# A change to a kernel

A Trainium2 kernel in raw Bass. Each change is traced through the code before it is run; then its result is given, and at the end why.

## The inputs

From the reference program:

~~~python
D_MODEL = 1024
BATCH = 1
SEQ = 512
DEPTH = 2
DEC_BATCH = 8
DEC_SEQ = 8
PAST_LEN = 2048
PAGE_SIZE = 128
HEAD_DIM = 64
MIX_WIDTH = D_MODEL
NSA_HEADS = 8
NSA_KV_HEADS = 2
NSA_GROUP = NSA_HEADS // NSA_KV_HEADS
NSA_WIDTH = NSA_HEADS * HEAD_DIM
KV_W = NSA_KV_HEADS * HEAD_DIM
CONV_CH = MIX_WIDTH - NSA_WIDTH
N_BRANCH = 3
CMP_BLOCK = 32
CMP_STRIDE = 16
CMP_HIDDEN = 128
SEL_BLOCK = 64
N_SELECT = 16
WINDOW = 512
CONV_WIDTH = 31
D_FF = 2816
FFN_CONV_WIDTH = 3
ROPE_THETA = 10000.0
EPS = 1e-6
Q_BLOCK = 128
GATE_COLS = NSA_HEADS * N_BRANCH
IN_COLS = NSA_WIDTH + 6 * KV_W + GATE_COLS + 2 * CONV_CH
kernel_name = "hymba_nsa_conformer_convffn_step"
~~~

The reference program's inputs, by name, type and shape:

~~~text
x_prompt: float32 [1, 512, 1024]
x_sample: float32 [8, 8, 1024]
cache_k_cmp: float32 [2, 160, 128, 2, 64]
cache_v_cmp: float32 [2, 160, 128, 2, 64]
cache_k_slc: float32 [2, 160, 128, 2, 64]
cache_v_slc: float32 [2, 160, 128, 2, 64]
state_k_win: float32 [2, 8, 512, 2, 64]
state_v_win: float32 [2, 8, 512, 2, 64]
state_conv: float32 [2, 8, 30, 512]
state_ffn_conv: float32 [2, 8, 2, 2816]
page_table: int32 [8, 16]
attn_norm: float32 [2, 1024]
w_in: float32 [2, 1024, 2328]
q_norm: float32 [2, 64]
k_norm: float32 [2, 3, 64]
kc_norm: float32 [2, 64]
cmp_pos: float32 [2, 32, 64]
cmp_w1_k: float32 [2, 2048, 128]
cmp_w2_k: float32 [2, 128, 64]
cmp_w1_v: float32 [2, 2048, 128]
cmp_w2_v: float32 [2, 128, 64]
conv_w: float32 [2, 31, 512]
conv_b: float32 [2, 512]
conv_ln_g: float32 [2, 512]
conv_ln_b: float32 [2, 512]
w_out: float32 [2, 1024, 1024]
ffn_norm: float32 [2, 1024]
w_up: float32 [2, 1024, 5632]
ffn_conv_w: float32 [2, 3, 2816]
ffn_conv_b: float32 [2, 2816]
w_down: float32 [2, 2816, 1024]
~~~

## The kernel

This version passes the check below. Parts that the changes do not touch are left out, as marked.

~~~python
from collections import defaultdict
from contextlib import ExitStack
import concourse.bass as bass
import numpy as np
from concourse import mybir
F32 = mybir.dt.float32
BF16 = mybir.dt.bfloat16
I32 = mybir.dt.int32
U32 = mybir.dt.uint32
ALU = mybir.AluOpType
ACT = mybir.ActivationFunctionType
X = mybir.AxisListType.X
ds = bass.ds
P = 128
DM, SEQ, DEPTH, DB, DS, PAST, PAGE = 1024, 512, 2, 8, 8, 2048, 128
HD, NH, NKV, G = 64, 8, 2, 4
CC = 512
DFF = 2816
WIN, CW, FW = 512, 31, 3
# ... lines 20 to 24 left out
NS = DB * DS
NT = SEQ + NS
HN = NT // 2
KD = DM // P
CT = CC // P
FT = DFF // P
# ... lines 31 to 42 left out
XSEG = CW - 1 + DS
XS0 = CW - 1 + SEQ
XW = XS0 + DB * XSEG
FSEG = FW - 1 + DS
FS0 = FW - 1 + SEQ
FWD = FS0 + DB * FSEG
FO_W = FWD - (FW - 1)
# ... lines 50 to 88 left out
def host_layouts(a):
# ... lines 90 to 98 left out
    w_up = a["w_up"].reshape(DEPTH, KD, P, 2, FT, P).transpose(0, 4, 3, 2, 1, 5)
# ... lines 100 to 113 left out
    hist = np.zeros((DEPTH, P, CT, DB, XSEG), f)
# ... lines 115 to 126 left out
def build(nc, I, O):
    ctx = ExitStack()
    with ctx:
# ... lines 130 to 132 left out
        catT = sb("catT", [P, KD, NT])
        XC = sb("XC", [P, CT, XW])
        WR = sb("WR", [P, 4, KD, P])
        rA = sb("rA", [P, KD * NT])
        rB = sb("rB", [P, 2 * FT * P])
        rC = sb("rC", [P, FT * NT])
        rD = sb("rD", [P, 8192])
# ... lines 140 to 167 left out
        ps = ctx.enter_context(nc.psum_tensor("ps", [P, 8, 512], F32))
        PV, FP = par[:, PV0:FP0], par[:, FP0:GN0]
        Gn, kcg, w2 = par[:, GN0:KG0], par[:, KG0:W20], par[:, W20:PARW]
        hT = rA[:, :].rearrange("p (k n) -> p k n", k=KD)
        WD = rB[:, :].rearrange("p (s n) -> p s n", s=2)
        Z = rC[:, 0:5 * QKVC].rearrange("p (t c) -> p t c", t=5)
        o = 5 * QKVC
        QT = rC[:, o:o + G * NT].rearrange("p (g n) -> p g n", g=G)
        o += G * NT
        KT = rC[:, o:o + 2 * NT].rearrange("p (b n) -> p b n", b=2)
        o += 2 * NT
# ... lines 179 to 187 left out
        DG = rD[:, 0:CW * P]
        kvc = [rD[:, 0:4096], rC[:, 0:4096]]
        actT = rC[:, :].rearrange("p (f n) -> p f n", f=FT)
        lowf = catT[0:64, 0:2, :].rearrange("p k n -> p (k n)")[:, 0:NCAND * NCAND]
# ... lines 192 to 196 left out
        S = rA[0:64, 0:2704]
        KwT = [rA[:, 2704:3216], XC[:, 0, CW - 1:XS0]]
        vwin = [rA[:, 3216:3728], XC[:, 1, CW - 1:XS0]]
        VN = [rA[0:DS, 3728:3984], XC[0:DS, 2, CW - 1:CW - 1 + 2 * P]]
        ksT, vsl = rB[:, 0:2048], rB[:, 2048:4096]
        PTS = rB[:, 4096:4096 + 23 * 64].rearrange("p (k n) -> p k n", k=23)
        w1 = [rD[:, 4096 + 2048 * i:6144 + 2048 * i].rearrange("p (j m) -> p j m", j=16) for i in range(2)]
        sq2 = [rD[:, 576 * i:576 * (i + 1)] for i in range(2)]
        nrs = rD[:, 1152:1728]
        gth = [rD[:, 2304 + 576 * i:2880 + 576 * i] for i in range(2)]
        GBf = [rD[:, 594 * i:594 * (i + 1)] for i in range(2)]
# ... lines 208 to 223 stand in the diff
            seen_of = defaultdict(int)
            def count(name, k=1):
                seen_of[name] += k
                return sh[name], seen_of[name]
            return seen_of, count
        def halves(ap):
            return ap.rearrange("p (a n) -> p a n", a=2)
        def flat(ap):
            return ap.rearrange("p a n -> p (a n)")
        block = ctx.enter_context(nc.Block())
        @block.sync
        def _(sp):
            seen_of, count = counter()
            def ring(s, src):
                seen_of["unit_made"] += 1
# ... lines 239 to 244 stand in the diff
                return [sp.value_load(pgs[0:1, b * 16 + g:b * 16 + g + 1], min_val=0, max_val=NPOOL - 1) for g in range(16)]
            def fetch_cmp(l, b, at):
                for g, page in enumerate(at):
                    sp.dma_start(kvc[b % 2][:, 256 * g:256 * (g + 1)],
                                 I["kvc"][l, ds(page, 1)].rearrange("a p e -> (a p) e")).then_inc(sh["kv_in"], 16)
            def fetch_window(l, b):
                q = b % 2
                sp.dma_start(KwT[q], I["kwT"][l, b]).then_inc(sh[f"win_in{q}"], 16)
                sp.dma_start(vwin[q], I["state_v_win"][l, b].rearrange("(p j) h d -> p (j h d)", j=4)).then_inc(sh[f"win_in{q}"], 16)
                sp.dma_start(VN[q][:, 0:P], O["s_v_slc"][l, b].rearrange("s h d -> s (h d)")).then_inc(sh[f"win_in{q}"], 16)
                sp.dma_start(VN[q][:, P:2 * P], O["s_v_win"][l, b, WIN - DS:WIN].rearrange("s h d -> s (h d)")).then_inc(sh[f"win_in{q}"], 16)
            def fetch_keys(l, b, at):
                for g, page in enumerate(at):
                    sp.dma_start(ksT[:, P * g:P * (g + 1)],
                                 I["ksT"][l, ds(page, 1)].rearrange("a p e -> (a p) e")).then_inc(sh["ks_in"], 16)
            def down(l, m):
                sp.dma_start(WD[:, m % 2], I["w_down"][l, m]).then_inc(sh[f"wd_in{m % 2}"], 16)
            for i in range(4):
                sp.dma_start(xT[:, 2 * i:2 * i + 2, :], I["x"][:, 2 * i:2 * i + 2, :]).then_inc(sh[f"x_in{i}"], 16)
            sp.dma_start(pgs[:, :], I["page_table"].rearrange("b m -> (b m)").rearrange("(a n) -> a n", a=1)).then_inc(sh["pages_in"], 16)
            for l in range(DEPTH):
                for s in range(4):
                    ring(s, I["w_glu"][l, s])
                if l:
                    sp.wait_ge(*count("down_made", KD))
# ... lines 270 to 273 left out
                sp.dma_start(rD[:, 4096:8192], I["w1"][l]).then_inc(sh["w1_in"], 16)
                for s in range(4):
                    ring(s, I["w_glu"][l, 4 + s])
                for ch in range(2, NCH):
                    sp.wait_ge(*count("z_made", 5))
                    qkv(l, ch)
                sp.wait_ge(*count("z_made", 10))
                sp.wait_ge(*count("glu_done", CT))
                sp.dma_start(O["uc"][l], XC[:, :, SEQ:XW]).then_inc(sh["uc_out"], 16)
                for s in range(4):
                    ring(s, I["w_out"][l, s])
                sp.wait_ge(sh["pages_in"], 16)
                sp.wait_ge(*count("pe_conv_made"))
                first = pages(0)
                fetch_cmp(l, 0, first)
                fetch_keys(l, 0, first)
                sp.wait_ge(*count("conv_made", CT - 1))
                sp.wait_ge(*count("uc_out", 16))
                if l + 1 < DEPTH:
                    sp.dma_start(XC[:, :, XS0:XW], I["hist"][l + 1].rearrange("p (c n) -> p c n", c=CT)).then_inc(sh["hist_in"], 16)
# ... lines 294 to 300 left out
                for b in range(DB):
                    if b:
                        sp.wait_ge(*count("pv_done"))
                    if b + 1 < DB:
                        fetch_window(l, b + 1)
                        sp.wait_ge(*count("slc_made"))
                        fetch_keys(l, b + 1, later)
                    if b + 2 < DB:
                        later = pages(b + 2)
                        sp.wait_ge(*count("hid_made", 2))
                        fetch_cmp(l, b + 2, later)
# ... lines 312 to 323 stand in the diff
                for m in range(2, KD):
                    sp.wait_ge(sh["down_made"], l * KD + m - 1)
                    down(l, m)
            for k in range(KD):
                sp.wait_ge(sh["x_upd"], (DEPTH * 2 - 1) * KD + k + 1)
                sp.dma_start(O["y"][:, k, :], xT[:, k, :]).then_inc(sh["y_out"], 16)
            sp.wait_ge(sh["y_out"], 16 * KD)
        @block.gpsimd
        def _(pool):
            seen_of, count = counter()
            pool.memset(ones[:, :], 1.0).then_inc(sh["const_ok"], 1)
            pool.memset(nhalf[:, :], -0.5).then_inc(sh["const_ok"], 1)
            pool.memset(flat(QB[:, :, :]), 0.0).then_inc(sh["const_ok"], 1)
            pool.memset(XC[:, :, 0:CW - 1], 0.0).then_inc(sh["const_ok"], 1)
# ... lines 338 to 344 left out
            def gather_values(l, b):
                gather(vsl, I["cache_v_slc"].rearrange("l n (c j) h d -> (l n c) (j h d)", j=CHUNK), chunks(l, b), "vs_in")
# ... lines 347 to 350 left out
            def layer(l):
# ... lines 352 to 355 left out
                pool.wait_ge(*count("z_made", 20))
# ... lines 357 to 372 left out
                if l == 0:
                    for d, s in (("s_k_win", "state_k_win"), ("s_v_win", "state_v_win")):
                        pool.dma_start(O[d].rearrange("l b w h d -> (l b) (w h d)")[:, 0:(WIN - DS) * P],
                                       I[s].rearrange("l b w h d -> (l b) (w h d)")[:, DS * P:WIN * P]).then_inc(sh["bulk_out"], 16)
# ... lines 377 to 382 left out
                pool.wait_ge(*count("h_made", 2 * KD))
# ... lines 384 to 386 left out
                for f in range(FT):
                    pool.wait_ge(*count("gb_ready"))
                    gb = GBf[f % 2]
                    pool.tensor_copy(FS[:, f, 0:2], gb[:, FS0 - 2:FS0])
                    pool.tensor_copy(FS[:, f, 2:18].rearrange("p (b n) -> p b n", b=DB),
                                     gb[:, FS0:FWD].rearrange("p (b n) -> p b n", b=DB)[:, :, FSEG - 2:FSEG]).then_inc(sh["fs_saved"], 1)
                pool.wait_ge(sh["fs_saved"], (l + 1) * FT)
                pool.dma_start(O["ff"][l], flat(FS)).then_inc(sh["ff_out"], 16)
# ... lines 395 to 400 left out
        def _(pe):
            mm, tr = pe.matmul, pe.transpose
            seen_of, count = counter()
            pe.wait_ge(sh["const_ok"], 4)
            def square_sum(k, bank, bufs, n):
                pe.wait_ge(*count("sq_made"))
                for hf in range(2):
                    ins = mm(ps[:, bank + hf, 0:HN], ones[:, :], bufs[k % 2][:, hf * HN:(hf + 1) * HN], start=k == 0, stop=k == n - 1)
                ins.then_inc(sh["sq_summed"], 1)
# ... lines 410 to 417 left out
            def ring_unit(n, rhs, bank, each=None):
                pe.wait_ge(*count(f"wr_in{n % 4}", 16))
                return unit(flat(WR[:, n % 4]), rhs, bank, each=each)
            def glu(l):
                for n in range(2 * CT):
                    if n % 2 == 0 and n >= 4:
                        pe.wait_ge(*count("glu_done"))
                    ring_unit(n, hT, 2 * (n % 4), "h_made" if n == 0 else None).then_inc(sh["unit_made"], 1)
                pe.wait_ge(*count("glu_done", 2))
            def project(l):
                for ch in range(NCH):
                    pe.wait_ge(*count(f"wd_in{ch % 2}", 16))
                    for t, m in TT:
                        if ch:
                            pe.wait_ge(*count("z_kept"))
# ... lines 433 to 435 left out
                        ins.then_inc(sh["z_made"], 1)
# ... lines 437 to 441 left out
                pe.wait_ge(*count("z_kept", 5))
            def convolve(l):
# ... lines 444 to 450 left out
                for c in range(CT):
                    pe.wait_ge(*count("conv_made" if c < CT - 1 else "pe_conv_kept"))
                    for hf in range(2):
                        ins = mm(ps[:, 5 + hf, 0:HN], ones[:, :], catT[:, CT + c, hf * HN:(hf + 1) * HN], start=c == 0, stop=c == CT - 1)
                ins.then_inc(sh["mu_made"], 1)
# ... lines 456 to 481 left out
            def keys_T(nb, bank):
                pe.wait_ge(*count("kn_made"))
                tr(ps[:, bank, 384:384 + nb], KN[0:nb, :], ident[0:nb, 0:nb]).then_inc(sh["kct_made"], 1)
# ... lines 485 to 513 left out
            def prompt(l):
                def scores(u):
# ... lines 516 to 523 left out
                    mm(ps[:, 4, 64 * (u % 2):64 * (u % 2) + NCP], q, KcT[2][hp, 0:NCP], start=True, stop=True).then_inc(sh["sc_made"], 1)
                def turn_p(u):
# ... lines 526 to 528 left out
                    for e, (o, cnt) in enumerate(((0, t + 1), (512, t + 1), (1024, 1))):
                        seen_of["pt_kept"] += 1
                        if seen_of["pt_kept"] > 2:
                            pe.wait_ge(sh["pt_kept"], seen_of["pt_kept"] - 2)
# ... lines 533 to 536 left out
                def weigh(u, base):
# ... lines 538 to 541 left out
                    if seen_of["o_kept"] > 1:
                        pe.wait_ge(sh["o_kept"], seen_of["o_kept"] - 1)
# ... lines 544 to 547 left out
                    mm(out, Vc[2][0:NCP, :], pt[0:NCP, 8, :], start=False, stop=True).then_inc(sh["o_made"], 1)
# ... lines 549 to 559 left out
                pe.wait_ge(sh["o_kept"], seen_of["o_kept"])
            def decode(l):
# ... lines 562 to 566 left out
                for b in range(DB):
# ... lines 568 to 574 left out
                    mm(rows[:, 7, 0:DS], QB[:, b, :], KT[:, 0, new], start=True, stop=True)
                    mm(rows[:, 7, DS:2 * DS], QB[:, b, :], KT[:, 1, new], start=True, stop=True)
                    mm(rows[:, 5, 16:16 + NCS], QB[:, b, :], KcT[b % 2][:, 0:NCS], start=True, stop=True).then_inc(sh["small_made"], 1)
                    pe.wait_ge(*count(f"win_in{b % 2}", 64))
                    mm(rows[:, 6, :], QB[:, b, :], KwT[b % 2], start=True, stop=True).then_inc(sh["win_made"], 1)
                    selected(b, 2)
                    seen_of["s_kept"] += 1
                    if seen_of["s_kept"] > 1:
                        pe.wait_ge(sh["s_kept"], seen_of["s_kept"] - 1)
                    selected(b, 3).then_inc(sh["slc_made"], 1)
                    pe.wait_ge(*count("pc_ready"))
                    mm(ps[0:NCS, 5, 256:320], S[:, 2576:2576 + NCS], grp[:, :], start=True, stop=True).then_inc(sh["pct_made"], 1)
                    pe.wait_ge(*count("pct_kept"))
                    mm(rows[:, 5, 320:320 + NCAND], PcT[0:NCS, :], ov[0:NCS, :], start=True, stop=True).then_inc(sh["imp_made"], 1)
# ... lines 589 to 591 left out
                    pe.wait_ge(*count("s_ready"))
                    for e in range(3):
# ... lines 594 to 599 left out
                        ins.then_inc(sh["st_made"], 1)
                    if b + 1 < DB:
                        sample_second(0)
                    pe.wait_ge(*count("st_kept", 3))
                    pe.wait_ge(*count("vs_in", 16))
                    out = ps[:, 3, 0:64]
                    for j in range(16):
                        mm(out, vsl[:, j * P:(j + 1) * P], PTS[:, j, :], start=j == 0, stop=False)
                    for j in range(4):
                        mm(out, vwin[b % 2][:, j * P:(j + 1) * P], PTS[:, 16 + j, :], start=False, stop=False)
                    for n in range(2):
                        mm(out, VN[b % 2][:, n * P:(n + 1) * P], PTS[0:DS, 20 + n, :], start=False, stop=False)
                    mm(out, Vc[b % 2][0:NCS, :], PTS[0:NCS, 22, :], start=False, stop=True).then_inc(sh["pv_done"], 1)
                    if b + 1 < DB:
                        sample_second(1)
                        keys_T(NCS, 4)
                pe.wait_ge(sh["s_kept"], seen_of["s_kept"])
                pe.wait_ge(*count("conv_done", 4))
            def mix(l):
                for n in range(KD):
                    if n >= 3:
                        pe.wait_ge(*count("x_upd"))
                    ring_unit(n, catT, 2 * (n % 3)).then_inc(sh["unit_made"], 1)
                    if n:
                        square_sum(n - 1, 6, sq2, KD)
# ... lines 625 to 635 stand in the diff
                for m in range(KD):
                    pe.wait_ge(*count(f"wd_in{m % 2}", 16))
                    if m >= 2:
                        pe.wait_ge(*count("x_upd"))
                    if m == 0:
                        for f in range(FT):
                            pe.wait_ge(*count("act_done"))
                            for hf in range(2):
                                ins = mm(ps[:, hf, 0:HN], WD[:, 0, f * P:(f + 1) * P], actT[:, f, hf * HN:(hf + 1) * HN],
                                         start=f == 0, stop=f == FT - 1)
                    else:
                        ins = unit(WD[:, m % 2], actT, 2 * (m % 2), FT)
                    ins.then_inc(sh["down_made"], 1)
# ... lines 649 to 652 left out
                pe.wait_ge(*count("x_upd", 2))
# ... lines 654 to 677 left out
        def _(act):
            seen_of, count = counter()
            def copy(out, in_):
                return act.activation(out, in_, ACT.Copy)
            act.dma_start(par[:, :], I["par"][0]).then_inc(sh["par_in"], 16)
            act.dma_start(XC[:, :, XS0:XW], I["hist"][0].rearrange("p (c n) -> p c n", c=CT)).then_inc(sh["hist_in"], 16)
            for dst, name in ((ident, "c_ident"), (rope, "c_rope"), (causal, "c_causal"), (cmpm, "c_cmpm"),
                              (seen, "c_seen"), (winm, "c_winm"), (newm, "c_newm"), (ov, "c_ov"), (sub, "c_sub"), (grp, "c_grp")):
                act.dma_start(dst[:, :], I[name]).then_inc(sh["const_in"], 16)
            act.dma_start(lowf, I["c_lower"]).then_inc(sh["const_in"], 16)
            act.dma_start(pgi[:, :], I["chunk_pages"]).then_inc(sh["const_in"], 16)
            def square(k, buf, src):
                if k >= 2:
                    act.wait_ge(*count("sq_summed"))
                act.activation(buf[k % 2], src, ACT.Square).then_inc(sh["sq_made"], 1)
# ... lines 693 to 695 left out
            def glu(l):
                for c in range(CT):
                    act.wait_ge(*count("unit_made", 2))
                    if c >= 2:
                        act.wait_ge(*count("glu_done"))
                    b0 = 4 * (c % 2) + 2
                    act.activation(halves(gth[c % 2]), ps[:, b0:b0 + 2, 0:HN], ACT.Tanh, scale=0.5).then_inc(sh["glu_gate"], 1)
# ... lines 703 to 711 left out
            def middle(l):
                for ch in range(NCH):
                    for t, m in TT:
                        act.wait_ge(*count("z_made"))
                        copy(Z[0:m, t, ch * CHW:(ch + 1) * CHW], ps[0:m, t, 0:CHW]).then_inc(sh["z_kept"], 1)
                act.wait_ge(*count("posb_made"))
                copy(posb[:, :], ps[:, 7, 0:2]).then_inc(sh["posb_kept"], 1)
                act.wait_ge(*count("z_kept", 20))
# ... lines 720 to 726 left out
                act.activation(catT[:, KD - 1, SEQ:NT], ps[:, 1, 0:NS], ACT.Identity, bias=PV[:, wcol + CW:wcol + CW + 1]).then_inc(sh["pe_conv_kept"], 1)
# ... lines 728 to 731 left out
                act.wait_ge(*count("sq_summed", 2))
# ... lines 733 to 736 left out
                for t, m in TT:
                    act.wait_ge(*count("tr_made"))
                    copy(QT[:, :, t * P:t * P + m], ps[:, (2 * t) % 4, 0:G * m].rearrange("p (g n) -> p g n", g=G)).then_inc(sh["tr_kept"], 1)
                    act.wait_ge(*count("tr_made"))
                    copy(KT[:, :, t * P:t * P + m], ps[:, (2 * t + 1) % 4, 0:2 * m].rearrange("p (g n) -> p g n", g=2)).then_inc(sh["tr_kept"], 1)
# ... lines 742 to 755 left out
            def values_kept(nb, to):
                act.wait_ge(*count("cmp_out"))
                copy(to[0:nb, :], ps[0:nb, 7, 256:384]).then_inc(sh["vct_kept"], 1)
            def keys_kept(nb, to):
                act.wait_ge(*count("kct_made"))
                copy(to[:, 0:nb], ps[:, 4, 384:384 + nb]).then_inc(sh["kct_kept"], 1)
# ... lines 762 to 767 left out
            def prompt(l):
# ... lines 769 to 777 left out
                def turned_p(u):
                    t = u % 4
                    for e, (o, cnt, w) in enumerate(((0, t + 1, P), (4, t + 1, P), (8, 1, NCP))):
                        act.wait_ge(*count("pt_made"))
                        copy(PT[u % 2][0:w, o:o + cnt, :],
                             ps[0:w, 6 + (3 * u + e) % 2, 0:cnt * P].rearrange("p (k n) -> p k n", n=P)).then_inc(sh["pt_kept"], 1)
                def out_kept(u):
                    g, h, t = u // 8, u // 4 % 2, u % 4
                    act.wait_ge(*count("o_made"))
                    hp = slice(HD * h, HD * (h + 1))
                    copy(catT[hp, g, t * P:(t + 1) * P], ps[hp, 5, (u % 2) * P:(u % 2 + 1) * P]).then_inc(sh["o_kept"], 1)
# ... lines 789 to 798 left out
                for c in range(CT):
# ... lines 800 to 802 left out
                    act.activation(thl[c % 2], catT[:, CT + c, :], ACT.Tanh, scale=0.5).then_inc(sh["ln_tanh"], 1)
                act.wait_ge(*count("conv_done", 2))
            def decode(l):
                for b in range(DB):
# ... lines 807 to 809 left out
                    act.wait_ge(*count("w_masked"))
                    act.activation(S[:, 2056:2576], S[:, 2056:2576], ACT.Exp, bias=st[0:64, 15:16], scale=SCALE, accum_out=st[0:64, 17:18])
                    act.wait_ge(*count("pct_made"))
                    copy(PcT[0:NCS, :], ps[0:NCS, 5, 256:320]).then_inc(sh["pct_kept"], 1)
                    act.wait_ge(*count("s_masked"))
                    act.activation(S[:, 0:2056], S[:, 0:2056], ACT.Exp, bias=st[0:64, 14:15], scale=SCALE, accum_out=st[0:64, 16:17]).then_inc(sh["s_exped"], 1)
                    if b + 1 < DB:
                        tanhed(0, NCS)
                    for e in range(3):
                        act.wait_ge(*count("st_made"))
                        if e < 2:
                            copy(PTS[:, 8 * e:8 * e + 8, :], ps[:, e, :].rearrange("p (k n) -> p k n", n=64)).then_inc(sh["st_kept"], 1)
                        else:
                            copy(PTS[:, 16:20, :], ps[:, 2, 0:256].rearrange("p (k n) -> p k n", n=64))
                            copy(PTS[0:DS, 20:22, :], ps[0:DS, 2, 256:384].rearrange("p (k n) -> p k n", n=64))
                            copy(PTS[0:NCS, 22, :], ps[0:NCS, 2, 384:448]).then_inc(sh["st_kept"], 1)
                    if b + 1 < DB:
                        tanhed(1, NCS)
                        keys_squared(NCS)
                    act.wait_ge(*count("pv_done"))
                    for h in range(2):
                        hp = slice(HD * h, HD * (h + 1))
                        ins = copy(catT[hp, 0:G, SEQ + b * DS:SEQ + (b + 1) * DS], ps[hp, 3, h * 32:(h + 1) * 32].rearrange("p (g i) -> p g i", g=G))
                    ins.then_inc(sh["s_kept"], 1)
                    if b + 1 < DB:
                        values_kept(NCS, Vc[(b + 1) % 2])
                        keys_kept(NCS, KcT[(b + 1) % 2])
# ... lines 837 to 861 stand in the diff
                    ready(k)
                    square(k, sq2, xT[:, k, :])
                act.wait_ge(*count("sq_summed", 2))
                root(nrs)
            def x_loaded(k):
                if k % 2 == 0:
                    act.wait_ge(*count(f"x_in{k // 2}", 16))
            def x_updated(k):
                act.wait_ge(*count("x_upd"))
            squares(x_loaded)
# ... lines 872 to 883 left out
        def _(dve):
            tt, ts, stt = dve.tensor_tensor, dve.tensor_scalar, dve.scalar_tensor_tensor
            seen_of, count = counter()
            def step(ins):
                ins.then_inc(sh["dve_step"], 1)
                dve.wait_ge(*count("dve_step"))
            def setup():
                dve.wait_ge(sh["const_in"], 16 * 12)
                dve.wait_ge(sh["const_ok"], 4)
                ts(idx[:, 0:DB], pgi[:, :], float(PAGE // CHUNK), sub[:, 0:1], ALU.mult, ALU.add).then_inc(sh["setup"], 1)
                dve.memset(MX[:, P:P + 32], 0.0).then_inc(sh["idx_made"], 1)
                dve.tensor_copy(lower[:, :], lowf).then_inc(sh["idx_made"], 1)
                dve.wait_ge(sh["setup"], 1)
                ts(idx[:, DB:2 * DB], idx[:, 0:DB], float(NPOOL * PAGE // CHUNK), None, ALU.add).then_inc(sh["idx_made"], 1)
            def rstd(bank, width, out):
                ts(halves(out), ps[:, bank:bank + 2, 0:HN], 1.0 / width, EPS, ALU.mult, ALU.add).then_inc(sh["var_made"], 1)
                dve.wait_ge(*count("std_made"))
                step(dve.reciprocal(out, out))
            def norm(which):
                dve.wait_ge(*count("sq_summed", KD))
# ... lines 904 to 909 stand in the diff
                    dve.wait_ge(*count("glu_gate"))
                    q = c % 2
                    step(ts(gth[q], gth[q], 0.5, 0.5, ALU.mult, ALU.add))
                    xc = XC[:, c, :]
                    b0 = 4 * q
                    tt(xc[:, CW - 1:CW - 1 + HN], gth[q][:, 0:HN], ps[:, b0, 0:HN], ALU.mult)
                    tt(xc[:, CW - 1 + HN:XS0], gth[q][:, HN:SEQ], ps[:, b0 + 1, 0:SEQ - HN], ALU.mult)
                    tt(xc[:, XS0:XW].rearrange("p (b n) -> p b n", b=DB)[:, :, CW - 1:XSEG],
                       gth[q][:, SEQ:NT].rearrange("p (b n) -> p b n", b=DB),
                       ps[:, b0 + 1, SEQ - HN:HN].rearrange("p (b n) -> p b n", b=DB), ALU.mult).then_inc(sh["glu_done"], 1)
            def convolve(l):
                dve.wait_ge(*count("glu_done", CT))
                for c in range(CT - 1):
                    xc, yc = XC[:, c, :], catT[:, CT + c, :]
                    xs = xc[:, XS0:XW].rearrange("p (b n) -> p b n", b=DB)
                    ys = yc[:, SEQ:NT].rearrange("p (b n) -> p b n", b=DB)
                    for k in range(CW):
                        w = PV[:, 16 + 34 * c + k:17 + 34 * c + k]
                        if k == 0:
                            bias = PV[:, 16 + 34 * c + CW:17 + 34 * c + CW]
                            ts(yc[:, 0:SEQ], xc[:, 0:SEQ], w, bias, ALU.mult, ALU.add)
                            ins = ts(ys, xs[:, :, 0:DS], w, bias, ALU.mult, ALU.add)
                        else:
                            stt(yc[:, 0:SEQ], xc[:, k:k + SEQ], w, yc[:, 0:SEQ], ALU.mult, ALU.add)
                            ins = stt(ys, xs[:, :, k:k + DS], w, ys, ALU.mult, ALU.add)
                        if k < CW - 1:
                            step(ins)
                    ins.then_inc(sh["conv_made"], 1)
            def head_means(t):
# ... lines 939 to 941 left out
                step(dve.tensor_reduce(ms, SQ[t % 2][0:m, :].rearrange("p (h d) -> p h d", h=14), X, ALU.add))
                ts(ms, ms, 1.0 / HD, EPS, ALU.mult, ALU.add).then_inc(sh["head_ms"], 1)
            def heads(t):
# ... lines 945 to 947 left out
                step(ts(gates, gates, 0.5, 0.5, ALU.mult, ALU.add))
# ... lines 949 to 959 left out
                tt(yq, zq, rq, ALU.mult)
                step(tt(yk, zk, rk, ALU.mult))
                tt(yq, yq, Gn[0:m, 0:HD].unsqueeze(1).to_broadcast([m, 8, HD]), ALU.mult)
                step(tt(yk, yk, Gn[0:m, HD:4 * HD].rearrange("p (j d) -> p j d", j=3).unsqueeze(2).to_broadcast([m, 3, 2, HD]), ALU.mult))
# ... lines 964 to 977 left out
            def heads_and_ln(l):
# ... lines 979 to 983 left out
                dve.wait_ge(*count("mu_made"))
                step(ts(halves(lnmu), ps[:, 5:7, 0:HN], 1.0 / CC, None, ALU.mult))
                for c in range(CT):
                    tt(catT[:, CT + c, :], catT[:, CT + c, :], lnmu, ALU.subtract).then_inc(sh["mu_taken"], 1)
                head_means(3)
                heads(2)
                dve.wait_ge(*count("sq_summed", CT))
# ... lines 991 to 994 left out
                for c in range(CT):
                    y = catT[:, CT + c, :]
                    step(tt(y, y, lnrs, ALU.mult))
                    ts(y, y, PV[:, 16 + 34 * c + 32:16 + 34 * c + 33], PV[:, 16 + 34 * c + 33:16 + 34 * c + 34], ALU.mult, ALU.add).then_inc(sh["ln_made"], 1)
            def gelu_in(n, nb):
# ... lines 1000 to 1003 left out
                stt(g, g, 1.0, x, ALU.add, ALU.mult).then_inc(sh["cmp_in"], 1)
                dve.wait_ge(*count("cmp_in"))
                ts(x, x, 0.5, None, ALU.mult).then_inc(sh["cmp_half"], 1)
            def gelu_out(n, nb):
# ... lines 1008 to 1010 left out
                stt(g, g, 1.0, x, ALU.add, ALU.mult).then_inc(sh["cmp_g"], 1)
            def key_norm(nb):
# ... lines 1013 to 1015 left out
                ts(KM[0:nb, 0:2], KM[0:nb, 0:2], 1.0 / HD, EPS, ALU.mult, ALU.add).then_inc(sh["kn_ms"], 1)
                dve.wait_ge(*count("kn_rs"))
                step(tt(kn, ps[0:nb, 4, 256:384].rearrange("p (h d) -> p h d", h=2), KM[0:nb, 2:4].unsqueeze(2).to_broadcast([nb, 2, HD]), ALU.mult))
                tt(kn, kn, kcg[0:nb, :].unsqueeze(1).to_broadcast([nb, 2, HD]), ALU.mult).then_inc(sh["kn_made"], 1)
# ... lines 1020 to 1025 left out
            def prompt(l):
                def mask(u):
# ... lines 1028 to 1030 left out
                    if seen_of["pt_made"] > 6:
                        dve.wait_ge(sh["pt_made"], seen_of["pt_made"] - 6)
# ... lines 1033 to 1057 left out
                for c in range(CT):
# ... lines 1059 to 1061 left out
                    tt(y, y, thl[c % 2], ALU.mult).then_inc(sh["conv_done"], 1)
            def decode(l):
                s = st[0:64]
                sc = S[:, 2576:2576 + NCS]
                if l:
                    dve.wait_ge(sh["s_kept"], l * DB)
                dve.wait_ge(*count("tr_kept", 10))
                for h in range(2):
                    hp = slice(HD * h, HD * (h + 1))
                    for g in range(G):
                        ins = dve.tensor_copy(QB[hp, :, 32 * h + 8 * g:32 * h + 8 * g + 8],
                                              QT[hp, g, SEQ:NT].rearrange("p (b i) -> p b i", b=DB))
                ins.then_inc(sh["qb_made"], 1)
                dve.wait_ge(*count("gates_in", 128))
                for b in range(DB):
                    dve.wait_ge(*count("small_made"))
                    step(dve.tensor_reduce(s[:, 0:1], ps[0:64, 5, 16:16 + NCS], X, ALU.max))
                    ts(s[:, 1:2], s[:, 0:1], -SCALE, None, ALU.mult).then_inc(sh["cmp_max"], 1)
                    dve.wait_ge(*count("win_made"))
                    for o, w, src, m, c in ((2048, DS, ps[0:64, 7, 0:DS], newm, 8), (2056, WIN, ps[0:64, 6, :], winm, 9),
                                            (2568, DS, ps[0:64, 7, DS:2 * DS], newm, 10)):
                        ins = dve.tensor_tensor_reduce(S[:, o:o + w], src, m[:, :], 1.0, -3.0e38, ALU.add, ALU.max, s[:, c:c + 1])
                    step(ins)
                    step(dve.tensor_reduce(s[:, 13:14], s[:, 9:11], X, ALU.max))
                    ts(s[:, 15:16], s[:, 13:14], -SCALE, None, ALU.mult).then_inc(sh["w_masked"], 1)
                    dve.wait_ge(*count("cmp_exp"))
                    step(ts(s[:, 3:4], s[:, 2:3], 1e-30, None, ALU.max))
                    step(dve.reciprocal(s[:, 3:4], s[:, 3:4]))
                    ts(sc, sc, s[:, 3:4], None, ALU.mult).then_inc(sh["pc_ready"], 1)
                    dve.wait_ge(*count("imp_made"))
                    step(dve.tensor_copy(impv[:, 0:NCAND], ps[0:64, 5, 320:320 + NCAND]))
# ... lines 1093 to 1097 left out
                    tt(gt, vj, vi, ALU.is_gt)
                    step(tt(eq, vj, vi, ALU.is_equal))
                    step(tt(S[:, 900:1800], S[:, 900:1800], lower[:, :], ALU.mult))
                    step(tt(S[:, 0:900], S[:, 0:900], S[:, 900:1800], ALU.add))
                    step(dve.tensor_reduce(impv[:, NCAND:2 * NCAND], gt, X, ALU.add))
                    step(ts(MX[:, P + 1:P + 1 + NCAND], impv[:, NCAND:2 * NCAND], NPICK - 0.5, NEG, ALU.is_gt, ALU.mult))
                    step(dve.tensor_copy(MX[:, 0:P].rearrange("p (n e) -> p n e", e=4), MX[:, P:P + 32].unsqueeze(2).to_broadcast([64, 32, 4])))
                    dve.wait_ge(*count("slc_made"))
                    for n in range(4):
                        ins = dve.tensor_tensor_reduce(S[:, n * 512:(n + 1) * 512].rearrange("p (j n) -> p j n", j=4),
                                                       ps[0:64, n, :].rearrange("p (j n) -> p j n", j=4),
                                                       MX[:, 0:P].unsqueeze(1).to_broadcast([64, 4, P]),
                                                       1.0, -3.0e38, ALU.add, ALU.max, s[:, 4 + n:5 + n])
                    step(ins)
                    step(dve.tensor_reduce(s[:, 12:13], s[:, 4:9], X, ALU.max))
                    ts(s[:, 14:15], s[:, 12:13], -SCALE, None, ALU.mult).then_inc(sh["s_masked"], 1)
# ... lines 1114 to 1116 left out
                    dve.wait_ge(*count("s_exped"))
                    step(ts(s[:, 16:18], s[:, 16:18], 1e-30, None, ALU.max))
                    step(dve.reciprocal(s[:, 16:18], s[:, 16:18]))
                    step(tt(s[:, 16:18], s[:, 16:18], GR[:, b * 3 + 1:b * 3 + 3], ALU.mult))
                    ts(S[:, 0:2056], S[:, 0:2056], s[:, 16:17], None, ALU.mult)
                    ts(S[:, 2056:2576], S[:, 2056:2576], s[:, 17:18], None, ALU.mult).then_inc(sh["s_ready"], 1)
                    if b + 1 < DB:
                        gelu_out(0, NCS)
                        gelu_in(1, NCS)
                        gelu_out(1, NCS)
# ... lines 1127 to 1150 stand in the diff
                    stt(af[:, SEQ:NT].rearrange("p (b n) -> p b n", b=DB), seg, 0.5,
                        up[:, SEQ:NT].rearrange("p (b n) -> p b n", b=DB), ALU.mult, ALU.mult).then_inc(sh["act_done"], 1)
            def contract(l):
                for m in range(KD):
                    dve.wait_ge(*count("down_made"))
                    xm = halves(xT[:, m, :])
                    b0 = 2 * (m % 2)
                    tt(xm, xm, ps[:, b0:b0 + 2, 0:HN], ALU.add).then_inc(sh["x_upd"], 1)
            setup()
            for l in range(DEPTH):
                dve.wait_ge(*count("par_in", 16))
                norm(0)
                glu(l)
                convolve(l)
                heads_and_ln(l)
                dve.wait_ge(*count("posb_kept"))
                compress(NCP)
                compress(NCS)
# ... lines 1169 to 1175 stand in the diff
OUTS = [("y", (P, KD, NT)), ("p_k_cmp", PK), ("p_v_cmp", PK), ("p_k_slc", PK),
        ("p_v_slc", PK), ("p_k_win", PK), ("p_v_win", PK), ("uc", (DEPTH, P, CT, XW - SEQ)), ("ff", (DEPTH, P, FT * 18)),
        ("s_k_cmp", SK), ("s_v_cmp", SK), ("s_k_slc", SK), ("s_v_slc", SK),
        ("s_k_win", SW), ("s_v_win", SW)]
def kernel(**inputs):
    from concourse.bacc import Bacc
    from concourse.bass_utils import run_bass_kernel_spmd
    nc = Bacc("TRN2", target_bir_lowering=False, num_devices=1)
    arrays, I, O = {}, {}, {}
    laid = host_layouts({n: np.asarray(a) for n, a in inputs.items()})
    laid["chunk_pages"] = np.repeat(laid["page_table"], PAGE // CHUNK, 1).T
    for name, a in list(host_tables().items()) + list(laid.items()):
        a = np.ascontiguousarray(a)
        arrays["in_" + name] = a
        I[name] = nc.dram_tensor("in_" + name, a.shape, mybir.dt.from_np(a.dtype), kind="ExternalInput").ap()
    for name, shape in OUTS:
        O[name] = nc.dram_tensor("out_" + name, shape, F32, kind="ExternalOutput").ap()
    build(nc, I, O)
    r = run_bass_kernel_spmd(nc, [arrays], core_ids=[0])
    o = {name: r.results[0]["out_" + name] for name, _ in OUTS}
    y = o["y"].transpose(2, 1, 0).reshape(NT, DM)
    uc = o["uc"].transpose(0, 3, 2, 1).reshape(DEPTH, XW - SEQ, CC)
    ff = o["ff"].reshape(DEPTH, P, FT, 18).transpose(0, 3, 2, 1).reshape(DEPTH, 18, DFF)
    p_conv = uc[:, None, 0:CW - 1]
    s_conv = uc[:, CW - 1:].reshape(DEPTH, DB, XSEG, CC)[:, :, DS:]
    return (y[None, 0:SEQ], y[SEQ:].reshape(DB, DS, DM),
            *[o["p_" + n] for n in ("k_cmp", "v_cmp", "k_slc", "v_slc", "k_win", "v_win")], p_conv, ff[:, None, 0:2],
            *[o["s_" + n] for n in ("k_cmp", "v_cmp", "k_slc", "v_slc", "k_win", "v_win")], s_conv,
            ff[:, 2:].reshape(DEPTH, DB, FW - 1, DFF))
~~~

## The check

Each version is built for the chip and then run in the instruction-level simulator with its race detector on. The run must end, and the outputs must be finite and agree with the reference within bounds. A version can fail by a data race, a semaphore race, a deadlock, NaN or inf, wrong values, a read of memory that it has not written, or a refusal by the build. The simulator fills memory that was never written with NaN and refuses most reads of bytes that still belong to an earlier tile.

## Change 1, to the kernel above

~~~diff
--- before.py
+++ after.py
@@ -208,16 +208,23 @@
         gcf = [rD[:, 1188 + 594 * i:1782 + 594 * i] for i in range(2)]
         thf = [rD[:, 2376 + 594 * i:2970 + 594 * i] for i in range(2)]
         upf = [rD[:, 3564 + 576 * i:4140 + 576 * i] for i in range(2)]
+        UH = [rD[:, 7160 + HN * i:7160 + HN * (i + 1)] for i in range(2)]
+        UV = rD[:, 7736:7736 + HN]
+        WS = [XC[:, :, CW - 1:XS0].rearrange("p s (k n) -> p s k n", k=4),
+              rD[:, 5112:7160].rearrange("p (s k n) -> p s k n", s=4, k=4)]
+        S4 = [WS[0][:, 3], WS[1][:, 3], rB[:, FT * P:FT * P + 512].rearrange("p (k n) -> p k n", k=4)]
+        HS = catT[:, :, :].rearrange("p k n -> p (k n)").rearrange("p (s k n) -> p s k n", s=4, k=4)
+        ring6 = [WR[:, i] for i in range(4)] + [rB[:, 2 * FT * P - KD * P * (2 - i):2 * FT * P - KD * P * (1 - i)].rearrange("p (k n) -> p k n", k=KD) for i in range(2)]
         FS = rD[:, 4716:4716 + FT * 18].rearrange("p (f n) -> p f n", f=FT)
         gates_dram = nc.dram_tensor("gates_scratch", (NS, 24), F32, kind="Internal").ap()
         names = ("x_in0 x_in1 x_in2 x_in3 const_in pages_in const_ok idx_made setup par_in hist_in w1_in uc_out "
-                 "wr_in0 wr_in1 wr_in2 wr_in3 wd_in0 wd_in1 unit_made z_made z_kept down_made sq_made sq_summed mu_made "
+                 "wr_in0 wr_in1 wr_in2 wr_in3 wr_in4 wr_in5 wd_in0 wd_in1 unit_made z_made z_kept down_made sq_made sq_summed mu_made "
                  "var_made std_made h_made glu_gate glu_done conv_made diag_made pe_conv_made pe_conv_kept mu_taken "
                  "ln_made ln_tanh conv_done head_sq head_ms head_rs qk_done kv_out gates_out gates_in tr_made tr_kept "
                  "posb_made posb_kept kv_in xt_tr xt_cp hid_made cmp_in cmp_half cmp_th cmp_g cmp_out kn_sq kn_ms kn_rs kn_made "
                  "kct_made kct_kept vct_kept sc_made masked exped p_ready pt_made pt_kept o_made o_kept ks_in vs_in "
                  "win_in0 win_in1 pv_done qb_made small_made slc_made win_made cmp_max cmp_exp pc_ready pct_made pct_kept "
-                 "imp_made w_masked s_masked s_exped s_ready st_made st_kept s_kept x_upd ff_kept gb_ready gc_done "
+                 "imp_made w_masked s_masked s_exped s_ready st_made st_kept s_kept x_upd t_made ws_made p1_made p1_kept first_made u_made last_made g1_ready c_taken gb_ready gc_done "
                  "fs_saved ff_tanh act_done gb_zero ff_out y_out bulk_out dve_step").split()
         sh = {n: ctx.enter_context(nc.semaphore(n)) for n in names}
         def counter():
@@ -239,6 +246,12 @@
                 if seen_of["unit_made"] > 4:
                     sp.wait_ge(sh["unit_made"], seen_of["unit_made"] - 4)
                 sp.dma_start(flat(WR[:, s]), src).then_inc(sh[f"wr_in{s}"], 16)
+            def up_ring(l, n):
+                s = (n + 4) % 6
+                seen_of["unit_made"] += 1
+                if n >= 2:
+                    sp.wait_ge(sh["unit_made"], seen_of["unit_made"] - 6)
+                sp.dma_start(flat(ring6[s]), I["w_up"][l, n]).then_inc(sh[f"wr_in{s}"], 16)
             def qkv(l, ch):
                 sp.dma_start(WD[:, ch % 2, 0:KD * CHW], I["w_qkv"][l, ch]).then_inc(sh[f"wd_in{ch % 2}"], 16)
             def pages(b):
@@ -312,12 +325,13 @@
                 sp.wait_ge(*count("slc_made"))
                 sp.wait_ge(*count("hid_made", 2))
                 sp.wait_ge(*count("pv_done"))
-                for m in range(2):
-                    down(l, m)
+                down(l, 0)
                 for s in range(4):
                     ring(s, I["w_out"][l, 4 + s])
                 for n in range(2 * FT):
-                    ring(n % 4, I["w_up"][l, n])
+                    up_ring(l, n)
+                sp.wait_ge(sh["unit_made"], seen_of["unit_made"])
+                down(l, 1)
                 if l + 1 < DEPTH:
                     sp.wait_ge(*count("act_done", FT))
                     sp.dma_start(par[:, :], I["par"][l + 1]).then_inc(sh["par_in"], 16)
@@ -625,11 +639,52 @@
                 square_sum(KD - 1, 6, sq2, KD)
                 pe.wait_ge(*count("x_upd", 3))
             def expand(l):
-                for n in range(2 * FT):
-                    if n >= 4:
-                        pe.wait_ge(*count("ff_kept"))
-                    ring_unit(n, hT, 2 * (n % 4), "h_made" if n == 0 else None).then_inc(sh["unit_made"], 1)
-                pe.wait_ge(*count("ff_kept", 4))
+                def product(bank, w, h):
+                    for k in range(4):
+                        ins = mm(ps[:, bank, 0:HN], w[:, k, :], h[:, k, :], start=k == 0, stop=k == 3)
+                    return ins
+                def units(f):
+                    return ring6[(2 * f + 4) % 6], ring6[(2 * f + 5) % 6]
+                left, right = slice(0, HN), slice(HN, NT)
+                def first(f):
+                    wg, wu = units(f)
+                    for s in ((2 * f + 4) % 6, (2 * f + 5) % 6):
+                        pe.wait_ge(*count(f"wr_in{s}", 16))
+                    if f >= 2:
+                        pe.wait_ge(*count("p1_kept"))
+                    if f == 0:
+                        pe.wait_ge(*count("h_made", 4))
+                    product(7 * (f % 2), wg[:, 0:4], hT[:, 0:4, left]).then_inc(sh["p1_made"], 1)
+                    pe.wait_ge(*count("ws_made"))
+                    if f == 0:
+                        pe.wait_ge(*count("t_made"))
+                    else:
+                        pe.wait_ge(*count("u_made"))
+                    product(2, WS[f % 2][:, 0], HS[:, 0])
+                    if f == 0:
+                        pe.wait_ge(*count("t_made"))
+                    product(3, WS[f % 2][:, 2], HS[:, 2])
+                    if f == 0:
+                        pe.wait_ge(*count("t_made"))
+                    product(1, WS[f % 2][:, 1], HS[:, 1]).then_inc(sh["first_made"], 1)
+                def rest(f):
+                    wg, wu = units(f)
+                    if f:
+                        pe.wait_ge(*count("c_taken"))
+                    product(4, wg[:, 4:8], hT[:, 4:8, left])
+                    product(5, S4[f % 3], hT[:, 4:8, right])
+                    if f == 0:
+                        pe.wait_ge(*count("t_made"))
+                        pe.wait_ge(*count("h_made", 4))
+                    product(6, wu[:, 4:8], HS[:, 3]).then_inc(sh["unit_made"], 2)
+                first(0)
+                for f in range(FT):
+                    if f + 1 < FT:
+                        first(f + 1)
+                    rest(f)
+                pe.wait_ge(*count("p1_kept", 2))
+                pe.wait_ge(*count("u_made"))
+                pe.wait_ge(*count("c_taken"))
                 pe.wait_ge(*count("fs_saved", FT))
             def contract(l):
                 last = l == DEPTH - 1
@@ -837,25 +892,20 @@
             def expand(l):
                 act.wait_ge(*count("gb_zero"))
                 act.wait_ge(*count("unit_made", KD))
+                def kept(f):
+                    act.wait_ge(*count("p1_made"))
+                    if f >= 2:
+                        act.wait_ge(*count("act_done"))
+                    copy(UH[f % 2], ps[:, 7 * (f % 2), 0:HN]).then_inc(sh["p1_kept"], 1)
+                    seg = GBf[f % 2][:, FS0:FWD].rearrange("p (b n) -> p b n", b=DB)
+                    copy(seg[:, :, 0:FW - 1], FP[:, f * 20 + 4:f * 20 + 20].rearrange("p (b n) -> p b n", b=DB)).then_inc(sh["g1_ready"], 1)
+                kept(0)
                 for f in range(FT):
-                    act.wait_ge(*count("unit_made"))
-                    if f >= 2:
-                        act.wait_ge(*count("fs_saved"))
-                        act.wait_ge(*count("act_done"))
-                    gb, b0 = GBf[f % 2], 4 * (f % 2)
-                    copy(gb[:, FW - 1:FW - 1 + HN], ps[:, b0, 0:HN])
-                    copy(gb[:, FW - 1 + HN:FS0], ps[:, b0 + 1, 0:SEQ - HN])
-                    seg = gb[:, FS0:FWD].rearrange("p (b n) -> p b n", b=DB)
-                    hist = FP[:, f * 20 + 4:f * 20 + 20].rearrange("p (b n) -> p b n", b=DB)
-                    copy(seg[:, :, 0:FW - 1], hist)
-                    copy(seg[:, :, FW - 1:FSEG], ps[:, b0 + 1, SEQ - HN:HN].rearrange("p (b n) -> p b n", b=DB)).then_inc(sh["gb_ready"], 1)
-                    act.wait_ge(*count("gb_ready"))
-                    act.sem_inc(sh["ff_kept"], 1)
-                    act.wait_ge(*count("unit_made"))
-                    copy(halves(upf[f % 2]), ps[:, b0 + 2:b0 + 4, 0:HN]).then_inc(sh["ff_kept"], 1)
+                    if f + 1 < FT:
+                        kept(f + 1)
                     act.wait_ge(*count("gc_done"))
                     act.activation(thf[f % 2][:, 0:FO_W], gcf[f % 2][:, 0:FO_W], ACT.Tanh, scale=0.5).then_inc(sh["ff_tanh"], 1)
-                act.wait_ge(*count("fs_saved", 2))
+                seen_of["unit_made"] += 2 * FT
                 act.wait_ge(*count("act_done", 2))
             def squares(ready):
                 for k in range(KD):
@@ -904,6 +954,7 @@
                 rstd(6, DM, nrs)
                 for k in range(KD):
                     stt(hT[:, k, :], xT[:, k, :], PV[:, 8 * which + k:8 * which + k + 1], nrs, ALU.mult, ALU.mult).then_inc(sh["h_made"], 1)
+                count("h_made", KD)
             def glu(l):
                 dve.wait_ge(*count("hist_in", 16))
                 for c in range(CT):
@@ -1127,24 +1178,74 @@
                         key_norm(NCS)
             def mix(l):
                 dve.wait_ge(*count("unit_made", 2 * CT))
+                for s in range(4):
+                    count(f"wr_in{s}", 16 * (2 * CT + KD) // 4)
                 for n in range(KD):
                     dve.wait_ge(*count("unit_made"))
                     xm = halves(xT[:, n, :])
                     b0 = 2 * (n % 3)
                     tt(xm, xm, ps[:, b0:b0 + 2, 0:HN], ALU.add).then_inc(sh["x_upd"], 1)
+            def weight_sums(f):
+                wg, wu = ring6[(2 * f + 4) % 6], ring6[(2 * f + 5) % 6]
+                w = WS[f % 2]
+                if f >= 2:
+                    dve.wait_ge(sh["first_made"], seen_of["first_made"] - 1)
+                for s in ((2 * f + 4) % 6, (2 * f + 5) % 6):
+                    dve.wait_ge(*count(f"wr_in{s}", 16))
+                step(tt(w[:, 0], wu[:, 0:4], wu[:, 4:8], ALU.add))
+                tt(w[:, 2], wg[:, 0:4], wu[:, 0:4], ALU.subtract)
+                step(tt(w[:, 1], w[:, 0], wg[:, 0:4], ALU.subtract))
+                tt(S4[f % 3], wg[:, 4:8], w[:, 1], ALU.subtract).then_inc(sh["ws_made"], 1)
+            def input_sums():
+                a11, a21 = hT[:, 0:4, 0:HN], hT[:, 4:8, 0:HN]
+                a12, a22 = hT[:, 0:4, HN:NT], hT[:, 4:8, HN:NT]
+                dve.wait_ge(sh["h_made"], seen_of["h_made"])
+                tt(HS[:, 0], a12, a11, ALU.subtract).then_inc(sh["t_made"], 1)
+                tt(HS[:, 2], a22, a12, ALU.subtract).then_inc(sh["t_made"], 1)
+                dve.wait_ge(*count("t_made", 2))
+                tt(HS[:, 1], a22, HS[:, 0], ALU.subtract).then_inc(sh["t_made"], 1)
+                dve.wait_ge(*count("t_made"))
+                tt(HS[:, 3], a21, HS[:, 1], ALU.subtract).then_inc(sh["t_made"], 1)
+                count("t_made")
+            def combine(l, f):
+                q = f % 2
+                up, gb = upf[q], GBf[q]
+                dve.wait_ge(*count("p1_kept"))
+                dve.wait_ge(*count("first_made"))
+                step(tt(UV, UH[q], ps[:, 1, 0:HN], ALU.add))
+                if f >= 2:
+                    dve.wait_ge(sh["fs_saved"], FT * l + f - 1)
+                tt(gb[:, FW - 1 + HN:FS0], UV[:, 0:SEQ - HN], ps[:, 2, 0:SEQ - HN], ALU.add)
+                tt(gb[:, FS0:FWD].rearrange("p (b n) -> p b n", b=DB)[:, :, FW - 1:FSEG],
+                   UV[:, SEQ - HN:HN].rearrange("p (b n) -> p b n", b=DB),
+                   ps[:, 2, SEQ - HN:HN].rearrange("p (b n) -> p b n", b=DB), ALU.add)
+                step(tt(up[:, 0:HN], UV, ps[:, 3, 0:HN], ALU.add))
+                tt(up[:, HN:NT], up[:, 0:HN], ps[:, 2, 0:HN], ALU.add).then_inc(sh["u_made"], 1)
             def expand(l):
-                seen_of["unit_made"] += 2 * FT
+                combine(l, 0)
                 for f in range(FT):
+                    q = f % 2
+                    gb = GBf[q]
+                    if f + 1 < FT:
+                        combine(l, f + 1)
+                    if f + 2 < FT:
+                        weight_sums(f + 2)
+                    dve.wait_ge(*count("unit_made", 2))
+                    seg = gb[:, FS0:FWD].rearrange("p (b n) -> p b n", b=DB)[:, :, FW - 1:FSEG]
+                    tt(upf[q][:, 0:HN], upf[q][:, 0:HN], ps[:, 6, 0:HN], ALU.add)
+                    tt(gb[:, FW - 1:FW - 1 + HN], UH[q], ps[:, 4, 0:HN], ALU.add)
+                    tt(gb[:, FW - 1 + HN:FS0], gb[:, FW - 1 + HN:FS0], ps[:, 5, 0:SEQ - HN], ALU.add)
+                    tt(seg, seg, ps[:, 5, SEQ - HN:HN].rearrange("p (b n) -> p b n", b=DB), ALU.add).then_inc(sh["gb_ready"], 1)
                     dve.wait_ge(*count("gb_ready"))
-                    q = f % 2
-                    gb, gc, th, up = GBf[q], gcf[q][:, 0:FO_W], thf[q][:, 0:FO_W], upf[q]
+                    dve.sem_inc(sh["c_taken"], 1)
+                    dve.wait_ge(*count("g1_ready"))
+                    gc, th, up = gcf[q][:, 0:FO_W], thf[q][:, 0:FO_W], upf[q]
                     w = [FP[:, f * 20 + k:f * 20 + k + 1] for k in range(4)]
                     step(ts(gc, gb[:, 0:FO_W], w[0], w[3], ALU.mult, ALU.add))
                     step(stt(gc, gb[:, 1:1 + FO_W], w[1], gc, ALU.mult, ALU.add))
                     stt(gc, gb[:, 2:2 + FO_W], w[2], gc, ALU.mult, ALU.add).then_inc(sh["gc_done"], 1)
                     dve.wait_ge(*count("ff_tanh"))
                     step(stt(th, th, 1.0, gc, ALU.add, ALU.mult))
-                    dve.wait_ge(*count("ff_kept", 2))
                     af = actT[:, f, :]
                     stt(af[:, 0:SEQ], th[:, 0:SEQ], 0.5, up[:, 0:SEQ], ALU.mult, ALU.mult)
                     seg = thf[q][:, FS0:FWD].rearrange("p (b n) -> p b n", b=DB)[:, :, 0:DS]
@@ -1169,7 +1270,10 @@
                 prompt(l)
                 decode(l)
                 mix(l)
+                weight_sums(0)
+                weight_sums(1)
                 norm(1)
+                input_sums()
                 expand(l)
                 contract(l)
 PK, SK, SW = (DEPTH, 1, SEQ, NKV, HD), (DEPTH, DB, DS, NKV, HD), (DEPTH, DB, WIN, NKV, HD)
~~~

### Trace

1. Hunks in order.
- Views: `UH`, `UV`, `WS[1]` in rD; `WS[0]` in XC; `S4[2]` and two ring slots in rB; `HS` over catT. Semaphores: `ff_kept` goes; `wr_in4/5`, `t_made`, `ws_made`, `p1_*`, `first_made`, `u_made`, `last_made`, `g1_ready`, `c_taken` come.
- Sync: `up_ring` over six slots; `down(l, 1)` moves after all units.
- PE `expand`: seven half-size products per f, banks 0/7, 1 to 6.
- ACT `expand`: keeps bank 0/7 and copies history; `upf` copies and `fs_saved` waits go.
- DVE: `norm` counts `h_made`; `mix` counts `wr_in`; `weight_sums`, `input_sums`, `combine`, new `expand`; calls in the layer loop.

2. Space. HN = 288, NT = 576. In rD, upf ends at 4716, FS runs 4716 to 5112, `WS[1]` 5112 to 7160, `UH` 7160 to 7736, `UV` 7736 to 8024, under 8192. rB has 5632 columns: WD[0] is 0 to 2816, `S4[2]` 2816 to 3328, ring6[4] 3584 to 4608, ring6[5] 4608 to 5632. catT has 8*576 = 4608 = 4*4*288. XC columns 30 to 542 are 512 = 4*128. All disjoint, except that WD[1] covers `S4[2]` and both slots.

3. Does `down(l, 1)` overwrite them too early? `sp.wait_ge(sh["unit_made"], seen_of["unit_made"])` asks 60 in layer 0 (16 + 44), which only `rest(21)` completes. PE has then read `S4` and the slots, and DVE's reads precede `ws_made`. PE needs `wd_in1` only at m = 1 of contract, so no cycle arises.

4. Ring slots. n = 0, 1 write slots 4, 5 without a wait, over vsl and PTS. SP has just taken the last `pv_done`, which PE raises after its final reads of both. n = 2 goes to slot 0 and waits 17+2-6 = 13: the 13th unit is w_out unit 4, the last reader of WR[0]. n = 5 waits 16. n = 6 goes to slot 4 and waits 17, met when `rest(0)` moves 16 to 18. n = 43 waits 54. In layer 1 `ring(0)` asks 57, already passed. Correct.

5. `wr_in` counts. Glu and mix give each of slots 0 to 3 four loads, 64; DVE's `16 * (2 * CT + KD) // 4` is 64. Both PE and DVE then count by `(2f+4)%6` and the next slot. A slot's next DMA follows `unit_made`, which follows DVE's read through `ws_made`, so no later increment can satisfy an earlier wait.

6. Algebra. With A = [[g lo, g hi],[u lo, u hi]] and B the left/right halves of h: w0 = u lo + u hi, w1 = w0 - g lo, w2 = g lo - u lo, S4 = g hi - w1. HS0 = b12-b11, HS2 = b22-b12, HS1 = b22-HS0, HS3 = b21-HS1. `UV` = P1 + S2·T2. Gate right = UV + bank 2 + bank 5. Up left = UV + bank 3 + bank 6, where the sign in HS3 turns the usual subtraction into an add. Up right = UV + bank 3 + bank 2, with no final term. Gate left = P1 + bank 4. This is Winograd's form exactly. `w_up` transposes to (l, f, gate/up, p, k, m), so 2f is gate.

7. `t_made`: the order is HS0, HS2, HS1, HS3, and PE takes 1, 2, 3, 4 before using indices 0, 2, 1, 3. DVE waits 2 before reading HS0 and one more before reading HS1, then counts the last. Four per layer on both sides. catT's last mix reads precede the `unit_made` that DVE took in `mix`.

8. PSUM. Bank 0/7: `first(f)` with f >= 2 waits `p1_kept` f-1, so the same bank's copy at f-2 is done. `first(1)` writes bank 7, which `rstd` read; PE already took four `h_made`, later than that read. Banks 1, 2, 3: `first(f+1)` waits `u_made`, raised by the last DVE reader. Banks 4, 5, 6: `rest(f)` waits `c_taken`, raised after `dve.wait_ge(*count("gb_ready"))`. At the end PE drains 20+2, 21+1 and 21+1, so contract may use banks 0 to 3. Each `tensor_tensor` has one PSUM input, within the Trainium skill's PSUM page rule.

9. Can WS or S4 be overwritten while in use? `weight_sums(f+2)` comes after `combine(f+1)`, whose `first_made` implies `first(f)` finished. `S4[(f+2)%3]` was last read by `rest(f-1)`, whose `unit_made` DVE took in the previous trip; for f = 1 it is `S4[0]`, read by `rest(0)`. Before layer 0's first call, XC's window data was read by PE ahead of mix, and w1 too. The uc DMA was waited for by SP, upstream of the windows.

10. Cycle check, f = 0: PE `first(0)` → ACT `kept(0)` → DVE `combine(0)` raises `u_made` → `first(1)` → `kept(1)` → `combine(1)`, `weight_sums(2)` (units 4, 5 need 15, 16) → `rest(0)` → DVE takes 18. Middle, f = 5: `kept(6)` needs `act_done` 5, raised by trip 4; `weight_sums(7)` needs units 14, 15, slots freed by `rest(4)`, already taken. f = 21 issues neither `first` nor sums. `g1_ready` is raised once per f. It runs through.

11. Removed waits. ACT dropped `fs_saved` before gb reuse. It now writes only history columns 0:2 of each segment, while Pool reads columns 8:10 and 512:514; disjoint. DVE's own gb write has `FT * l + f - 1`, which covers Pool's f-2. ACT also dropped the final `fs_saved` before squares overwrite GBf; PE still takes all FT before contract, and `down_made` then `x_upd` carry that to ACT.

12. `kept(1)` writes up to rD 1180, inside `nrs` (from 1152). ACT first waits `gb_zero`. The gpsimd lines raising it are left out, but they stand after `count("h_made", 2 * KD)`, and `nrs` is finished by then. For the zero columns, DVE reaches them through `g1_ready`.

13. DVE read-after-write. The VectorE page says same-engine order alone leaves stale reads. UV has a step; gate right is written before the `step` on up left; up right is read only after `gb_ready` and later steps; w0 and w1 each have a step. `upf[q]` reuse follows `p1_kept`, raised by the ACT copy that rewrites `UH[q]`; for f >= 2 that copy followed `act_done(f-2)`.

14. `then_inc(sh["unit_made"], 2)` on a matmul: the overview of the Trainium skill speaks of compute semaphores going by 1. Whether 2 is refused is not stated; the waiters' thresholds hold either way with 2. It remains a small build risk. Consumers: DVE 44, ACT adds `2 * FT`, SP 44.

15. Weighing: no printed line yields a fault. The riskiest access is `weight_sums` overwriting S4 in rotation, closed by `dve.wait_ge(*count("unit_made", 2))` of the previous trip. Next comes the matmul increment of 2, then left-out users of high rD. The forecast is a pass.

Verdict before the run: it passes the check (chance of passing: 87 in 100).

### Result

The version passed the check. It also gave the right result on a Trainium2 chip.

## Why change 1 passed

A near version failed with a data race:

~~~text
RaceCondition: Single-core race (core 0)
WRITE(rD) without proper synchronization with prior op READ(rD) which is Pool instruction #147, but this WRITE is only synchronized with Pool instructions through #146.
Prior Instruction I-6118 :  PL TensorCopy wait:S[gb_ready]>=23 out=[dt.float32@rD_set+4716:[[8192, 128], [1, 2]]] in=[dt.float32@rD_set+512:[[8192, 128], [1, 2]]] 
Current Instruction I-19488 : DVE TensorTensor wait:S[fs_saved]>=21 out=[dt.float32@rD_set+290:[[8192, 128], [1, 224]]] in=[dt.float32@rD_set+7736:[[8192, 128], [1, 224]], dt.float32@ps_set+1024:[[4096, 128], [1, 224]]] op=AluOpType.add 
  Fil
~~~

From that version to this one:

~~~diff
--- before.py
+++ after.py
@@ -1208,5 +1208,5 @@
                 tt(HS[:, 3], a21, HS[:, 1], ALU.subtract).then_inc(sh["t_made"], 1)
                 count("t_made")
-            def combine(f):
+            def combine(l, f):
                 q = f % 2
                 up, gb = upf[q], GBf[q]
@@ -1215,5 +1215,5 @@
                 step(tt(UV, UH[q], ps[:, 1, 0:HN], ALU.add))
                 if f >= 2:
-                    dve.wait_ge(*count("fs_saved"))
+                    dve.wait_ge(sh["fs_saved"], FT * l + f - 1)
                 tt(gb[:, FW - 1 + HN:FS0], UV[:, 0:SEQ - HN], ps[:, 2, 0:SEQ - HN], ALU.add)
                 tt(gb[:, FS0:FWD].rearrange("p (b n) -> p b n", b=DB)[:, :, FW - 1:FSEG],
@@ -1223,10 +1223,10 @@
                 tt(up[:, HN:NT], up[:, 0:HN], ps[:, 2, 0:HN], ALU.add).then_inc(sh["u_made"], 1)
             def expand(l):
-                combine(0)
+                combine(l, 0)
                 for f in range(FT):
                     q = f % 2
                     gb = GBf[q]
                     if f + 1 < FT:
-                        combine(f + 1)
+                        combine(l, f + 1)
                     if f + 2 < FT:
                         weight_sums(f + 2)
~~~

The easiest break is reuse of `GBf[f % 2]`: DVE now writes it in `combine` while Pool may still be copying its columns for trip f-2. `dve.wait_ge(sh["fs_saved"], FT * l + f - 1)` keeps it right. Pool raises `fs_saved` once per f, 22 per layer, so in layer 1 at f = 2 the wait asks 23, the save of that layer's f = 0.

The near version used `dve.wait_ge(*count("fs_saved"))`. `combine` reaches it only for f >= 2, 20 times a layer. In layer 0 the values agree (f = 2 asks 1). In layer 1 at f = 2 it asks 21, already met by layer 0's 22. The message names the pair: a Pool TensorCopy waiting `gb_ready` >= 23 reads rD from 512, which is `gb[:, FS0 - 2:FS0]` with FS0 = 514. The DVE add waits `fs_saved` >= 21 and writes rD 290 to 513, which is `gb[:, FW - 1 + HN:FS0]`. They overlap at columns 512 and 513.

The old ACT code counted 20 and then `act.wait_ge(*count("fs_saved", 2))`, making 22; the change removes both. The rule comes from the code and the message: a threshold on a semaphore never cleared must include every earlier layer's increments.

The trace in hindsight. Step 11 decided it: it found that ACT's removed `fs_saved` waits are replaced on DVE by `FT * l + f - 1`, covering Pool's f-2, though it did not work the layer 1 value, 23. Step 15 ranked the S4 rotation as riskiest instead; the near run shows that the gb reuse was the delicate place. Step 12 rests on left-out lines: where `gb_zero` is raised is not printed, so its order after `nrs` was a guess. The pass settles step 14's doubt, as the increment of 2 on a matmul was built and ran, on the chip too, and it shows no failure from the left-out users of high rD that step 15 mentions.

To carry over. When a wait moves to another engine and is skipped for a loop's first trips, compute its threshold in the second layer and check that the skipped increments are still counted.
